# A change to a kernel

A Trainium2 kernel in raw Bass. Each change is traced through the code before it is run; then its result is given, and at the end why.

## The inputs

From the reference program:

~~~python
D_MODEL = 1024
BATCH = 1
SEQ = 512
DEPTH = 2
GRID_W = 64
CTX_LEN = 256
N_MIXERS = 2
N_HEADS = 16
HEAD_DIM = D_MODEL // N_HEADS
NA_KH = 8
NA_KW = 16
SWA_KV_HEADS = 4
SWA_GROUP = N_HEADS // SWA_KV_HEADS
SWA_WINDOW = 128
SWA_BLOCK = 128
D_FF = 4 * D_MODEL
ROPE_BASE = 10000.0
NORM_EPS = 1e-6
NEG_INF = -1e30
N_NA_LAYERS = (DEPTH + 1) // 2
N_SWA_LAYERS = DEPTH // 2
EPS = 1e-6
DA_HEADS = 8
DA_QK_DIM = 64
DA_V_DIM = 2 * DA_QK_DIM
DA_WIDTH = DA_HEADS * DA_V_DIM
Q_BLOCK = 128
ML_HEADS = 4
ML_QK_DIM = 128
ML_V_DIM = 256
ML_WIDTH = ML_HEADS * ML_V_DIM
ML_CHUNK = 128
CONV_WIDTH = 4
SG_GROUPS = 8
SG_CHUNK = 128
SG_WIDTH = 2 * D_MODEL
SG_GROUP_DIM = SG_WIDTH // SG_GROUPS
EVEN_SIZES = (
    DA_HEADS * 2 * DA_QK_DIM,
    DA_HEADS * 2 * DA_QK_DIM,
    DA_WIDTH,
    DA_WIDTH,
    2 * ML_HEADS * ML_QK_DIM,
    ML_WIDTH,
    ML_HEADS,
    ML_HEADS,
    ML_WIDTH,
    ML_WIDTH,
)
EVEN_IN = sum(EVEN_SIZES)
ODD_SIZES = (SG_WIDTH, SG_WIDTH, SG_WIDTH)
def setup_inputs(seed=0):
    out = dict(first_inputs(seed))
    for name, value in second_inputs(seed + 1).items():
        if name != "x":
            out[name + "_2"] = value
    return out
def setup_inputs(seed=0):
    import zlib
    import numpy as np
    out = dict(_drawn_inputs(seed))
    spreads = {}
    factors = {'g_mix': 8.0,
     'g_mlp': 2.837,
     'na_q_gain': 8.0,
     'na_k_gain': 8.0,
     'na_rpb': 8.0,
     'swa_q_gain': 8.0,
     'swa_k_gain': 8.0,
     'swa_sink': 8.0,
     'l0_b_igate_2': 64.0,
     'l0_conv_b_2': 28.59,
     'l0_lambda_q1_2': 18.622,
     'l0_lambda_k1_2': 3.608,
     'l0_lambda_q2_2': 3.496,
     'l0_lambda_k2_2': 200.0,
     'l1_sg_norm_g_2': 29.44,
     'l0_pre_g_2': 3.869,
     'l0_b_fgate_2': 3.567,
     'l0_da_head_g_2': 8.0,
     'l0_ml_head_g_2': 8.0,
     'l0_post_g_2': 6.79,
     'l1_pre_g_2': 4.105,
     'l1_b_spatial_2': 7.535,
     'l1_post_g_2': 7.058}
    for name, (base, spread) in spreads.items():
        noise = np.random.default_rng([zlib.crc32(name.encode()), seed]).standard_normal(out[name].shape)
        drawn = base * np.exp(spread * noise) if base else spread * noise
        out[name] = __import__('jax').numpy.asarray(drawn.astype(out[name].dtype))
    for name, factor in factors.items():
        out[name] = (out[name] * factor).astype(out[name].dtype)
    return out
~~~

## The kernel

This version passes the check below. Parts that the changes do not touch are left out, as marked.

~~~python
from contextlib import ExitStack
import numpy as np
import concourse.bass as bass
from concourse import mybir
ALU = mybir.AluOpType
ACT = mybir.ActivationFunctionType
F32 = mybir.dt.float32
F32R = mybir.dt.float32r
AX_X = mybir.AxisListType.X
P = 128
DM = 1024
KT = DM // P
LAT = 512
CTX = 256
TOK = LAT + CTX
HEADS = 16
DH = 64
PAIRS = HEADS // 2
# ... lines 19 to 23 left out
GRID_H, LOC = 8, 256
# ... lines 25 to 43 left out
CONST_COLS = [("ident", P), ("ones", P), ("halves", P), ("swap", P), ("cos", LAT), ("sin", LAT),
# ... lines 45 to 53 left out
        self.sem, self.base = sem, CREDIT
    def plan(self, before=(), body=(), rounds=0, after=()):
# ... lines 56 to 60 left out
    def at(self, name, i=None, back=0):
        before, body, after = self.parts
        if name in before:
            return self.base + before.index(name) + 1
        if name in after:
            return self.base + len(before) + len(body) * self.rounds + after.index(name) + 1
        const = self.base + len(before) + body.index(name) + 1 - back * len(body)
        return i * len(body) + const
    def so_far(self, i=None):
        before, body, _ = self.parts
# ... lines 71 to 83 left out
        before, body, _ = self.parts
# ... lines 85 to 110 left out
def allocate(nc, ctx):
# ... lines 112 to 116 left out
    m.sem = sem
# ... lines 118 to 125 left out
    m.cst = sb("cst_sb", [P, CST["swap"][1]])
# ... lines 127 to 130 left out
    m.bank = ctx.enter_context(nc.psum_tensor("bank", [P, 8, 512], F32))
# ... lines 132 to 135 left out
    m.A, m.D, m.G, m.E = (Steps(sem(x)) for x in
                          ("scalar_steps", "vector_steps", "gpsimd_steps", "tensor_steps"))
# ... lines 138 to 147 left out
    def spent(name, n):
        m.counted[name][1] += n
    m.shared, m.spent = shared, spent
# ... lines 151 to 156 left out
def cst(m, name):
    a, b = CST[name]
    return m.cst[:, a:b]
# ... lines 160 to 184 left out
        ins = eng.tensor_tensor(m.wl[:, s, w], m.raw[:, s, w], m.wh[:, s, w].bitcast(F32), ALU.subtract)
# ... lines 186 to 211 left out
def keep_busy(pe, m, out, n):
    for _ in range(n):
        pe.matmul(out, cst(m, "ones"), m.cst[:, 0:LAT], start=True, stop=True)
# ... lines 215 to 242 left out
class Stats:
# ... lines 244 to 262 left out
    def sum(self, pe, outs):
        pe.wait_ge(*self.added(5))
        for x, part in enumerate((self.acc, self.sq[0], self.sq[1])):
            if x:
                pe.wait_ge(*self.squared(5 + x))
            for out, cut in outs:
                ins = pe.matmul(out, cst(self.m, "ones"), cut(part), start=(x == 0), stop=(x == 2))
# ... lines 270 to 281 left out
class Norm:
# ... lines 283 to 299 left out
    def pe(self, pe):
        m, D = self.m, self.m.D
        pe.wait_ge(D.sem, D.at(f"n_add{KT - 1}"))
        for a, b, _ in spans(self.tok):
            ins = pe.matmul(m.lin[0][:, a:b], cst(m, "ones"), self.acc[:, a:b], start=True, stop=True)
# ... lines 305 to 312 left out
class Ahead:
    def __init__(self, m, first, second, slots):
# ... lines 315 to 317 left out
        for s in range(2):
            m.spent(f"ahead_in{s}", 16 * len(self.loads[s]))
        m.spent("ahead_hi", slots)
        m.spent("ahead_lo", slots)
# ... lines 322 to 342 left out
        ins = eng.tensor_tensor(m.wl[:, s, w], m.raw[:, s, w], m.wh[:, s, w].bitcast(F32), ALU.subtract)
# ... lines 344 to 353 left out
class Apply:
    def __init__(self, m, rstd, tok, gain, shift, tmp, by_columns=False):
# ... lines 356 to 359 left out
        for x in ("scaled", "high", "low"):
            m.spent("norm_" + x, len(self.items))
# ... lines 362 to 366 left out
    def act(self, act, first=0, last=None):
        m = self.m
        for n, (k, a, b, w) in list(enumerate(self.items))[first:last]:
# ... lines 370 to 426 left out
def prologue(nc, m):
    A, D, E = m.A, m.D, m.E
    FIRST = 8
    with ExitStack() as ctx:
# ... lines 431 to 445 left out
        with nc.Block() as block:
            @block.sync
            def _(sp):
                sp.dma_start(m.vec[:, :], m.in_vec).then_inc(vec_in, 16)
                sp.dma_start(m.cst[:, :], m.in_cst[:, 0:CST["swap"][1]]).then_inc(m.small_in, 16)
# ... lines 451 to 472 left out
            def _(pe):
# ... lines 474 to 486 left out
                pe.matmul(m.bank[:, 5, 0:2], cst(m, "ones"), m.misc[:, 2:4], start=True,
# ... lines 488 to 494 left out
            def _(dve):
# ... lines 496 to 508 left out
                dve.tensor_reduce(m.sel[:, :], cst(m, "ident").rearrange("p (g c) -> p c g", g=4)[:, 0:2, :], AX_X,
# ... lines 510 to 516 left out
                for n, (name, f) in enumerate((("q_na", DH ** -0.5), ("q_swa", DH ** -0.5),
# ... lines 518 to 544 left out
class Modulation:
# ... lines 546 to 553 left out
    def half(i, j):
        return (4 + 6 * i + j), 26 + 3 * i + (0, 0, 1, 2, 2, 1)[j], (0, 1, 0, 0, 1, 1)[j]
# ... lines 556 to 563 left out
        m, at = self.m, self.step
# ... lines 565 to 578 left out
    def turn(self, pe, out, place):
        for t in range(2):
            for x in range(2):
                q = (2 * t + x) * P
                ins = pe.transpose(out[:, q:q + P], self.acc[:, place, x, t * P:t * P + P], cst(self.m, "ident"))
# ... lines 584 to 592 left out
    def columns(self, pe, out, place):
        for t in range(2):
            for x in range(2):
                ins = pe.matmul(out[:, 2 * t + x:2 * t + x + 1], self.acc[:, place, x, t * P:t * P + P],
                                cst(self.m, "ones")[:, 0:1], start=True, stop=True)
        return ins
def mlp_stage(nc, m, layer, tok, rstd, first, second):
# ... lines 600 to 602 left out
    with ExitStack() as ctx:
# ... lines 604 to 642 left out
        with nc.Block() as block:
            @block.sync
            def _(sp):
                if ada:
# ... lines 647 to 650 left out
                    def modulation(i, j):
                        h, chunk, part = ada.half(i, j)
# ... lines 653 to 811 left out
            def _(dve):
# ... lines 813 to 840 left out
                def modulation(i, j):
                    h, chunk, part = ada.half(i, j)
# ... lines 843 to 847 left out
                def added(name, i, out, chunks):
                    dve.wait_ge(E.sem, E.at(name, i))
                    for x, c in enumerate(chunks):
# ... lines 851 to 908 left out
class Attention:
    def __init__(self, sb, m, units, s_sb, sink=None, kn="kn", v_step="e_v"):
        self.m, self.units, self.s_sb, self.sink, self.kn, self.v_step = m, units, s_sb, sink, kn, v_step
        n = len(units)
        self.n = n
        self.per = n // len({u["head"] for u in units})
# ... lines 915 to 919 left out
        for u in range(n):
# ... lines 921 to 927 left out
            e += [f"pt{u}"]
            self.order.append((f"pt{u}", (u + 1) % 2, "A"))
# ... lines 930 to 936 left out
    def near(self, u):
        return self.units[u]["near"]
# ... lines 939 to 949 left out
    def soft(self, act, i, u):
        m, A, st = self.m, self.m.A, self.stat[:, u, :]
        act.wait_ge(m.D.sem, m.D.at(("mn" if self.sink is not None else "m") + str(u), i))
        act.wait_ge(*self.two_back(m.E, "pt", u, i))
# ... lines 954 to 962 left out
    def act(self, act, i, banks, pt_copies, y_rows, yh, y_tok, between):
        m, A = self.m, self.m.A
        self.soft(act, i, 0)
        for u in range(self.n):
            if u + 1 < self.n:
                self.soft(act, i, u + 1)
            act.wait_ge(m.E.sem, m.E.at(f"pt{u}", i))
            own(act, A, i)
            for dst, src in pt_copies(u, m.lin[banks.buffer(f"pt{u}")]):
# ... lines 972 to 984 left out
        bank, st = m.lin[2 + u % 2], self.stat[:, u, :]
# ... lines 986 to 1045 left out
        bank, near = m.lin[2 + u % 2], self.near(u)
# ... lines 1047 to 1051 left out
    def pe(self, pe, i, banks, query, keys, weigh):
# ... lines 1053 to 1055 left out
        for u in range(self.n):
# ... lines 1057 to 1059 left out
            freed = banks.freed(f"pt{u}", i)
# ... lines 1061 to 1064 left out
            out = m.lin[banks.buffer(f"pt{u}")]
            for n, c in enumerate(cols):
                ins = pe.transpose(out[:, n * P:n * P + P], self.e[:, u % 2, c:c + P], cst(m, "ident"))
            ins.then_inc(*m.E.mark(f"pt{u}"))
# ... lines 1069 to 1076 left out
        ins = dve.scalar_tensor_tensor(out=m.h[:, n, a:b], in0=m.lin[buffer][:, a:b],
                                       scalar=m.mod[:, layer, gate, n, w:w + 1], in1=m.h[:, n, a:b],
                                       op0=ALU.mult, op1=ALU.add)
    ins.then_inc(*m.D.mark(f"e_{name}"))
PER_UNIT = ("scored", "turned", "weighed", "maxed", "exped", "copied", "inverted", "normed")
class Count:
    def __init__(self, sem, base=0):
        self.sem, self.base = sem, base
    def at(self, n):
        return self.sem, self.base + n
# ... lines 1087 to 1098 left out
def na_stage(nc, m):
    A, D, E = m.A, m.D, m.E
    QK, NEAR = 3, 4
    with ExitStack() as ctx:
# ... lines 1103 to 1109 left out
        e = sb("e", [P, 2, LOC + CTX])
        pt = sb("pt", [P, 2, LOC + CTX])
        stat = sb("stat", [P, 2, 16])
        norm = Apply(m, m.rstd, TOK, lambda k, w: m.gsc[:, 0, 0, k, w:w + 1],
                     lambda k, w: m.mod[:, 0, 0, k, w:w + 1],
                     [pt[:, 0, :], pt[:, 1, :], s_sb[:, :, :].rearrange("p h n -> p (h n)")], by_columns=True)
        after = Stats(m, (qkn[:, 0, 0, :], qkn[:, 0, 1, :]), qkn[:, 1, 0, :], m.rstd[:, :])
# ... lines 1117 to 1123 left out
        scored, turned, weighed, maxed, exped, copied, inverted, normed = (m.shared(n) for n in PER_UNIT)
# ... lines 1125 to 1137 left out
        fill = {f: n for n, f in enumerate(fills)}
        projected, summed_sq = (0, 1, 3), (2, 4, 5)
        chunk_at, c = {}, 8
        for n, at in ((3, (1, 3)), (4, (7,)), (5, (9,)), (6, (12,)), (7, (14,)), (8, (17,)), (9, (19,)), (10, (22,)),
                      (11, (24,)), (12, (27,)), (13, (29,)), (14, (32, 33)), (15, (34, 36))):
# ... lines 1143 to 1162 left out
        use = {x: n for n, x in enumerate(order)}
# ... lines 1164 to 1172 left out
        def half(hd):
            return slice(DH * hd, DH * hd + DH)
        WHOLE, UPPER, LOWER = slice(0, P), slice(0, DH), slice(DH, P)
# ... lines 1176 to 1186 left out
        with nc.Block() as block:
# ... lines 1188 to 1258 left out
            def _(act):
# ... lines 1260 to 1273 left out
                def rstd(i, p):
                    n = use["qk", i, summed_sq[p]]
                    act.wait_ge(*lin.ready(n))
                    act.activation(sq[:, p, :], lin.out(n), ACT.Ln, bias=m.misc[:, 0:1],
                                   scale=1.0 / DH).then_inc(lin.free[n % 2].sem)
# ... lines 1279 to 1295 left out
                def exps(G):
# ... lines 1297 to 1299 left out
                    if G:
                        act.wait_ge(*turned.at(G))
                    if t < NEAR:
# ... lines 1303 to 1305 left out
                        for hd in range(2):
                            ins = act.activation(e[:, hd, LOC:LOC + CTX], s[:, hd, LOC:LOC + CTX], ACT.Exp,
                                                 bias=st[:, 4 + hd:5 + hd], accum_out=st[:, 10 + hd:11 + hd])
                    else:
                        for hd in range(2):
                            for c in range(2):
                                q = 2 * hd + c
                                ins = act.activation(e[:, hd, c * CTX:c * CTX + CTX],
                                                     s[:, hd, c * CTX:c * CTX + CTX], ACT.Exp,
                                                     bias=st[:, 4 + q:5 + q], accum_out=st[:, 8 + q:9 + q])
                    ins.then_inc(exped.sem)
                def copy(G):
                    i, t = groups[G]
                    act.wait_ge(*turned.at(G + 1))
                    if G:
                        act.wait_ge(*weighed.at(G))
                    act.activation(pt[:, :, :], banks(G), ACT.Copy).then_inc(copied.sem)
                def high_y(G):
# ... lines 1324 to 1328 left out
                    else:
                        ins = act.activation(yh[:, i % 4, LAT:TOK], banks(G)[:, 0, 0:CTX], ACT.Copy)
# ... lines 1331 to 1345 left out
                for G, (i, t) in enumerate(groups):
# ... lines 1347 to 1377 left out
            def _(dve):
                def normalise_qk(i, p):
# ... lines 1380 to 1384 left out
                    else:
                        for x in range(2):
                            y, c = qk_part(i, p)[:, x, :], slice(x * CTX, x * CTX + CTX)
# ... lines 1388 to 1390 left out
                def maximum(G):
# ... lines 1392 to 1404 left out
                    dve.tensor_reduce(st[:, 2:4], s[:, :, LOC:LOC + CTX], AX_X, ALU.max, negate=True)
# ... lines 1406 to 1413 left out
                def normalise(G):
# ... lines 1415 to 1417 left out
                    if t < NEAR:
# ... lines 1419 to 1422 left out
                        for hd in range(2):
                            x = e[:, hd, local(t).start:LOC + CTX]
                            ins = dve.tensor_scalar(x, x, st[:, 12 + hd:13 + hd], None, ALU.mult)
                    else:
                        dve.reciprocal(st[:, 12:16], st[:, 8:12]).then_inc(inverted.sem)
                        dve.wait_ge(*inverted.at(G + 1))
                        for q in range(4):
                            x = e[:, q // 2, q % 2 * CTX:q % 2 * CTX + CTX]
                            ins = dve.tensor_scalar(x, x, st[:, 12 + q:13 + q], None, ALU.mult)
                    ins.then_inc(normed.sem)
                def low_y(G):
# ... lines 1434 to 1438 left out
                    else:
                        hi, lo = (y[:, i % 4, LAT:TOK] for y in (yh, yl))
                        o = banks(G)[:, 0, 0:CTX]
                    dve.tensor_tensor(lo, o, hi.bitcast(F32), ALU.subtract).then_inc(set_free.sem)
                def gated(j, x):
# ... lines 1444 to 1446 left out
                    for u in range(3):
# ... lines 1448 to 1454 left out
                        else:
                            for k in (2 * x, 2 * x + 1):
                                ins = dve.scalar_tensor_tensor(
                                    out=m.h[:, k, LAT:TOK], in0=lin.out(n)[:, k % 2 * CTX:k % 2 * CTX + CTX],
# ... lines 1459 to 1466 left out
                for G, (i, t) in enumerate(groups):
# ... lines 1468 to 1499 left out
            def _(pe):
# ... lines 1501 to 1517 left out
                def qk(i, p):
# ... lines 1519 to 1525 left out
                    for x in ((p,) if p < 2 else (0, 1)):
                        a, b = (0, LAT) if p < 2 else (LAT, TOK)
                        o = out if p < 2 else out[:, x * CTX:x * CTX + CTX]
# ... lines 1529 to 1535 left out
                def sums(i, p):
# ... lines 1537 to 1539 left out
                    pe.matmul(lin.out(n), cst(m, "halves"), sq[:, p, :], start=True, stop=True).then_inc(lin_done.sem)
# ... lines 1541 to 1553 left out
                def output(j, x):
# ... lines 1555 to 1560 left out
                    for u in range(3):
                        n = use["wo", j, 3 * x + u]
                        pe.wait_ge(*lin.before(n))
                        for k in ((2 * x + u,) if u < 2 else (2 * x, 2 * x + 1)):
                            a, b = (0, LAT) if u < 2 else (LAT, TOK)
                            o = lin.out(n) if u < 2 else lin.out(n)[:, k % 2 * CTX:k % 2 * CTX + CTX]
# ... lines 1567 to 1572 left out
                def scores(G):
# ... lines 1574 to 1580 left out
                    if t < NEAR:
                        c = slice(t * P, t * P + P)
                        a, b = (GRID_H * x for x in NA_KEYS[t])
                        for o, keys in ((local(t), slice(a, b)), (slice(LOC, LOC + CTX), slice(LAT, TOK))):
                            for hd in range(2):
                                r = half(hd)
                                ins = pe.matmul(s[:, hd, o], q[r, c], k[r, keys], start=True, stop=True)
                    else:
                        for c in range(2):
                            for hd in range(2):
                                r = half(hd)
                                ins = pe.matmul(s[:, hd, c * CTX:c * CTX + CTX], q[r, LAT + c * P:LAT + c * P + P],
                                                k[r, LAT:TOK], start=True, stop=True)
                    ins.then_inc(scored.sem)
                def turn(G):
# ... lines 1596 to 1598 left out
                    for hd in range(2):
                        if t < NEAR:
                            for b, ((x, y), _, _) in enumerate(LOCAL[t]):
                                pe.transpose(s[0:y - x, hd, b * P:b * P + P], e[:, hd, x:y], cst(m, "ident"))
                            for x in (LOC, LOC + P):
                                ins = pe.transpose(s[:, hd, x:x + P], e[:, hd, x:x + P], cst(m, "ident"))
                        else:
                            for b in range(2):
                                for c in range(2):
                                    o = (2 * b + c) * P
                                    ins = pe.transpose(s[:, hd, o:o + P],
                                                       e[:, hd, c * CTX + b * P:c * CTX + b * P + P], cst(m, "ident"))
                    ins.then_inc(turned.sem)
                def weigh(G):
                    i, t = groups[G]
                    s, vp = banks(G), v[:, i // 2 % 2, :, i % 2 * P:i % 2 * P + P]
                    pe.wait_ge(*copied.at(G + 1))
# ... lines 1616 to 1618 left out
                    if t < NEAR:
                        blocks = [(tile, keys) for _, tile, keys in LOCAL[t]] + [(4, WHOLE), (5, WHOLE)]
                        for b, (tile, keys) in enumerate(blocks):
                            for hd in range(2):
                                r = half(hd)
                                ins = pe.matmul(s[r, 0, 0:P], vp[keys, tile, r], pt[keys, hd, b * P:b * P + P],
                                                start=(b == 0), stop=(b == 3))
                    else:
                        for b in range(2):
                            for hd in range(2):
                                r = half(hd)
                                ins = pe.matmul(s[r, 0, 0:CTX], vp[:, 4 + b, r], pt[:, hd, b * CTX:b * CTX + CTX],
# ... lines 1631 to 1641 left out
                for G, (i, t) in enumerate(groups):
# ... lines 1643 to 1685 left out
        for name in PER_UNIT:
            m.spent(name, len(groups))
    finish_stage(m, 3 * PAIRS, 0)
    return after
def key_loads(m, at):
    out = []
    for g in range(KV_HEADS):
        part = slice(g % 2 * DH, g % 2 * DH + DH)
# ... lines 1694 to 1696 left out
def swa_stage(nc, m, rstd_u):
    A, D, E = m.A, m.D, m.E
    TILES, PRE = 4, N_ADA + 3 * PAIRS + 32
    with ExitStack() as ctx:
        sb = scratch(nc, ctx, m)
        v = sb("v", [P, 6, KV_HEADS * DH])
# ... lines 1703 to 1708 left out
        e = sb("e", [P, 2, 3 * P + 1 + CTX])
        pt = sb("pt", [P, 3, LAT])
        stat = sb("stat", [P, 2, 16])
        norm = Apply(m, rstd_u, TOK, lambda k, w: m.gsc[:, 1, 0, k, w:w + 1],
                     lambda k, w: m.mod[:, 1, 0, k, w:w + 1], [pt[:, n, :] for n in range(3)] + [e[:, n, 0:LAT] for n in range(2)])
        after = late_stats(m)
# ... lines 1715 to 1723 left out
        scored, turned, weighed, maxed, exped, copied, inverted, normed = (m.shared(n) for n in PER_UNIT)
# ... lines 1725 to 1734 left out
        fill = {f: n for n, f in enumerate(fills)}
        slot = {f: n % 2 for n, f in enumerate(fills)}
# ... lines 1737 to 1754 left out
        use = {x: n for n, x in enumerate(order)}
# ... lines 1756 to 1759 left out
        units = [(i, t) for i in range(PAIRS) for t in range(TILES)]
# ... lines 1761 to 1765 left out
        def width(f, p):
            return CTX if f[0] == "kk" and p else LAT
        def key_half(g, hd, cols):
            return kt[half(hd), g // 2 * 2 + (g % 2 ^ hd), cols]
# ... lines 1770 to 1777 left out
        def half(hd):
            return slice(DH * hd, DH * hd + DH)
# ... lines 1780 to 1782 left out
        def context_scores(s, t, hd):
            return s[:, hd, CTX:LAT] if near(t)[2] == CTX else s[:, 2, hd * CTX:hd * CTX + CTX]
        with nc.Block() as block:
            @block.sync
            def _(sp):
                def load(f):
# ... lines 1789 to 1795 left out
                    else:
                        for g in range(KV_HEADS):
                            sp.dma_start(m.raw[:, s, g * KT * DH:(g + 1) * KT * DH],
                                         m.stream[PRE + 3 * g + 1, :, KT * P:KT * (P + DH)]).then_inc(
# ... lines 1800 to 1814 left out
            def _(pool):
                for n, f in list(enumerate(fills))[2:]:
# ... lines 1817 to 1820 left out
            def _(act):
# ... lines 1822 to 1832 left out
                    act.activation(sq_of(f, p), out, ACT.Square).then_inc(squared.sem)
                    act.activation(x_of(f, p), out, ACT.Copy,
                                   scale=col(m, f[0][0] + "_swa")).then_inc(lin.free[n % 2].sem)
                def rstd(f, p):
                    n = use[f + (total_of[p],)]
                    act.wait_ge(*lin.ready(n))
                    t = sq_of(f, p)
                    act.activation(t, lin.out(n)[:, 0:width(f, p)], ACT.Ln, bias=m.misc[:, 0:1], scale=1.0 / DH).then_inc(
                        lin.free[n % 2].sem)
                    act.wait_ge(*lin.read(n))
                    act.activation(t, t, ACT.Exp, scale=-0.5).then_inc(rstd_done.sem)
                def spread_keys(j):
                    act.wait_ge(*roped.at(item["kk", j] + 2))
                    act.activation(kt[half(0), 2 * j + 1, :], kt[half(1), 2 * j, :], ACT.Copy)
                    act.activation(kt[half(1), 2 * j + 1, :], kt[half(0), 2 * j, :], ACT.Copy).then_inc(spread.sem)
                def values(p):
                    n = use["vv", 0, p]
                    act.wait_ge(*lin.ready(n))
                    act.wait_ge(*roped.at(2))
                    act.activation(v[:, 2 * p:2 * p + 2, :].rearrange("p t n -> p (t n)"), lin.out(n),
                                   ACT.Copy).then_inc(lin.free[n % 2].sem)
                def exps(G):
                    i, t = units[G]
# ... lines 1856 to 1862 stand in the diff
                    for hd in range(2):
                        ins = act.activation(e[:, hd, 3 * P + 1:3 * P + 1 + CTX], context_scores(s, t, hd), ACT.Exp,
                                             bias=st[:, 4 + hd:5 + hd], accum_out=st[:, 10 + hd:11 + hd])
                    ins.then_inc(exped.sem)
# ... lines 1867 to 1881 stand in the diff
                    act.activation(yh[:, i % 4, t * P:t * P + P], banks(G)[:, 2, 0:P], ACT.Copy).then_inc(y_high.sem)
                norm.act(act, 0, KT + 2)
                square(("q", 0), 0)
                square(("q", 0), 1)
                norm.act(act, KT + 2)
                square(("kk", 0), 0)
                rstd(("q", 0), 0)
                high(("vv", 0))
                square(("kk", 0), 1)
                rstd(("q", 0), 1)
                rstd(("kk", 0), 0)
                values(0)
                rstd(("kk", 0), 1)
                spread_keys(0)
                values(1)
                exps(0)
                values(2)
                for G, (i, t) in enumerate(units):
                    b = beside[i]
                    copy(G)
                    if G + 1 < len(units):
                        exps(G + 1)
                    if t == 0 and b[0] in ("kk", "q"):
# ... lines 1905 to 1925 left out
            def _(dve):
# ... lines 1927 to 1943 left out
                def maximum(G):
                    i, t = units[G]
# ... lines 1946 to 1954 left out
                    c = s[:, 0:2, CTX:LAT] if w == CTX else s[:, 2, :].rearrange("p (h n) -> p h n", h=2)
# ... lines 1956 to 1965 left out
                def normalise(G):
                    i, t = units[G]
# ... lines 1968 to 1973 left out
                    for hd in range(2):
                        y = e[:, hd, 3 * P - w:3 * P + 1 + CTX]
                        ins = dve.tensor_scalar(y, y, st[:, 12 + hd:13 + hd], None, ALU.mult)
                    ins.then_inc(normed.sem)
                def low_y(G):
                    i, t = units[G]
# ... lines 1980 to 1997 left out
                for G, (i, t) in enumerate(units):
                    b = beside[i]
                    if G + 1 < len(units):
# ... lines 2001 to 2009 left out
                    if G + 1 < len(units):
# ... lines 2011 to 2026 left out
            def _(pe):
# ... lines 2028 to 2071 left out
                def sums(f, p):
# ... lines 2073 to 2075 left out
                    pe.matmul(lin.out(n)[:, 0:width(f, p)], cst(m, "halves"), sq_of(f, p), start=True, stop=True).then_inc(lin_done.sem)
                def swaps(f, p):
# ... lines 2078 to 2080 left out
                    pe.matmul(lin.out(n), cst(m, "swap"), x_of(f, p), start=True, stop=True).then_inc(lin_done.sem)
                def values(p):
# ... lines 2083 to 2088 left out
                    for a in range(2):
                        o = lin.out(n)[:, a * CTX:a * CTX + CTX].rearrange("p (g n) -> p g n", g=KV_HEADS)
# ... lines 2091 to 2109 left out
                def scores(G):
                    i, t = units[G]
                    s, g = banks(G), i // 2
                    a, b, w, _ = near(t)
                    if t == 0:
                        pe.wait_ge(*(roped.at(i % 2 + 1) if g == 0 else roped.at(item["q", g] + i % 2 + 1)))
                        if i % 4 == 0:
                            pe.wait_ge(*spread.at(i // 4 + 1))
                    q, c = qt[:, g % 2, i % 2, :], slice(t * P, t * P + P)
                    A_, B_ = half(0), half(1)
                    pe.matmul(s[:, 0, 0:w], q[A_, c], key_half(g, 0, slice(a, b)), start=True, stop=True)
                    pe.matmul(s[:, 1, 0:w], q[B_, c], key_half(g, 1, slice(a, b)), start=True, stop=True)
                    if w == CTX:
                        pe.matmul(context_scores(s, t, 0), q[A_, c], key_half(g, 0, slice(LAT, TOK)), start=True, stop=True)
                        pe.matmul(context_scores(s, t, 1), q[B_, c], key_half(g, 1, slice(LAT, TOK)), start=True,
                                  stop=True).then_inc(scored.sem)
                    else:
                        if G >= 2:
                            pe.wait_ge(*set_free[G % 2].at(G // 2))
                        pe.matmul(context_scores(s, t, 0), q[A_, c], key_half(g, 0, slice(LAT, TOK)), start=True,
                                  stop=True).then_inc(first_ctx.sem)
                        pe.wait_ge(*first_ctx.at(2 * i + (t == 2) + 1))
                        pe.matmul(context_scores(s, t, 1), q[B_, c], key_half(g, 1, slice(LAT, TOK)), start=True,
                                  stop=True).then_inc(scored.sem)
                def turn(G):
                    i, t = units[G]
                    s, w = banks(G), near(t)[2]
# ... lines 2137 to 2144 stand in the diff
                    ins.then_inc(turned.sem)
                def weigh(G):
# ... lines 2147 to 2153 stand in the diff
                        pe.wait_ge(*lin.read(use["vv", 0, 1]))
# ... lines 2155 to 2160 stand in the diff
                                :, 2, hd * CTX + (k - n) * P:hd * CTX + (k - n + 1) * P]
                            ins = pe.matmul(s[half(hd), 2, 0:P], v[:, tile, g * DH:g * DH + DH], p, start=(k == 0),
                                            stop=(k == n + 1))
                    ins.then_inc(weighed.sem)
                keep_busy(pe, m, lin.out(0), 2)
                queries_first()
                keys(0, 0)
                sums(("q", 0), 0)
                swaps(("q", 0), 0)
                keys(0, 1)
                sums(("q", 0), 1)
                swaps(("q", 0), 1)
                sums(("kk", 0), 0)
                swaps(("kk", 0), 0)
                values(0)
                sums(("kk", 0), 1)
                values(1)
                scores(0)
                scores(1)
                values(2)
                for G, (i, t) in enumerate(units):
                    b = beside[i]
                    turn(G)
                    if t < 2 and b[0] == "q":
                        queries(b[1], t)
                    if t < 2 and b[0] == "kk":
                        keys(b[1], t)
                    if t == 2 and b[0] in ("kk", "q"):
                        swaps(b, 0)
                        sums(b, 1)
                    if t == 3 and b[0] == "q":
                        swaps(b, 1)
                    if b[0] == "wo" and i in (3, 5):
                        output(b[1], 2 * t)
                        output(b[1], 2 * t + 1)
                    if b[0] == "wo" and i in (6, 7):
                        output(b[1], 4 * (i - 6) + t)
                    weigh(G)
                    if t == 1 and b[0] in ("kk", "q"):
                        sums(b, 0)
                    if G + 2 < len(units):
                        scores(G + 2)
                for k in range(KT):
                    output(3, k)
# ... lines 2205 to 2211 stand in the diff
    dve.wait_ge(m.E.sem, m.E.at(name, i))
    own(dve, m.D, i)
    dve.tensor_tensor(m.y[:, n, :], m.lin[buffer][:, 0:LAT], m.y[:, n, :],
                      ALU.add).then_inc(*m.D.mark(f"e_{name}"))
def diff_stage(nc, m, rstd_u):
    A, D, E = m.A, m.D, m.E
    H, TILES, PRE = 8, 4, N_ADA + 3 * PAIRS + 32 + 3 * KV_HEADS + 32
    m.y = m.ctx.enter_context(nc.sbuf_tensor("y_sum", [P, KT, LAT], F32))
    with ExitStack() as ctx:
        sb = scratch(nc, ctx, m)
        causal = sb("causal", [P, LAT])
        qk = sb("qk", [P, 2, 2, LAT])
        v = sb("v", [P, 2, TILES, 2 * P])
        z, gate = sb("z", [P, 2, LAT]), sb("gate", [P, 2, LAT])
        s_sb, e, pt = sb("s", [P, 2, LAT]), sb("e", [P, 2, LAT]), sb("pt", [P, LAT])
        stat = sb("stat", [P, 2, 8])
        o, sq = sb("o", [P, LAT]), sb("sq", [P, LAT])
        yh, yl = sb("y_hi", [P, 4, LAT], F32R), sb("y_lo", [P, 4, LAT], F32R)
        norm = Apply(m, rstd_u, LAT, lambda k, w: col(m, "pre0")[:, k:k + 1], None,
                     [t[:, n, :] for t in (z, gate) for n in range(2)])
        def count(name):
            return Count(m.sem("diff_" + name))
        chunk_in = [count("chunk_in0"), count("chunk_in1")]
# ... lines 2235 to 2237 left out
        scored, turned, weighed, maxed, exped, copied, inverted, normed = (m.shared(n) for n in PER_UNIT)
# ... lines 2239 to 2254 left out
        fill = {f: n for n, f in enumerate(fills)}
# ... lines 2256 to 2272 left out
        use = {x: n for n, x in enumerate(order)}
# ... lines 2274 to 2276 left out
        for n, f in list(enumerate(fills))[2:]:
            total[n % 2] += 16 * (1 if f[0] == "qk" else 2)
            landings[f] = total[n % 2]
        units = [(i, t) for i in range(H) for t in range(TILES)]
# ... lines 2281 to 2286 left out
        def half(c):
            return slice(DH * c, DH * c + DH)
        with nc.Block() as block:
# ... lines 2290 to 2323 left out
            def _(act):
# ... lines 2325 to 2330 left out
                def query(i):
                    n = use["q", i]
                    act.wait_ge(*lin.ready(n))
                    act.activation(qk[:, i % 2, 0, :], lin.out(n), ACT.Copy, scale=DH ** -0.5).then_inc(
# ... lines 2335 to 2351 left out
                def exps(G):
                    i, t = units[G]
                    st, w = stat[:, G % 2, :], (t + 1) * P
                    act.wait_ge(*maxed.at(G + 1))
                    if G:
                        act.wait_ge(*turned.at(G))
# ... lines 2358 to 2361 left out
                def copy(G):
                    i, t = units[G]
                    act.wait_ge(*turned.at(G + 1))
                    if G:
                        act.wait_ge(*weighed.at(G))
                    act.activation(pt[:, 0:(t + 1) * P], banks(G)[:, 0, 0:(t + 1) * P], ACT.Copy).then_inc(copied.sem)
# ... lines 2368 to 2397 left out
                for G, (i, t) in enumerate(units):
# ... lines 2399 to 2402 left out
                    if G + 1 < len(units):
# ... lines 2404 to 2452 left out
            def _(dve):
                def maximum(G):
                    i, t = units[G]
# ... lines 2456 to 2465 left out
                def combine(G):
                    i, t = units[G]
# ... lines 2468 to 2509 left out
                for G, (i, t) in enumerate(units):
# ... lines 2511 to 2516 left out
                    if G + 1 < len(units):
# ... lines 2518 to 2549 left out
            def _(pe):
# ... lines 2551 to 2601 left out
                def sums(i):
# ... lines 2603 to 2605 left out
                    pe.matmul(lin.out(n), cst(m, "ones"), sq[:, :], start=True, stop=True).then_inc(lin_done.sem)
# ... lines 2607 to 2618 left out
                def scores(G):
                    i, t = units[G]
# ... lines 2621 to 2624 left out
                    for c in range(2):
                        r = half(c)
# ... lines 2627 to 2629 left out
                def turn(G):
                    i, t = units[G]
                    pe.wait_ge(*normed.at(G + 1))
                    for b in range(t + 1):
                        ins = pe.transpose(banks(G)[:, 0, b * P:b * P + P], e[:, 0, b * P:b * P + P], cst(m, "ident"))
                    ins.then_inc(turned.sem)
                def weigh(G):
                    i, t = units[G]
                    pe.wait_ge(*copied.at(G + 1))
# ... lines 2639 to 2643 left out
                    for b in range(t + 1):
                        ins = pe.matmul(o_bank(i)[:, t * P:t * P + P], v[:, i // 2 % 2, b, i % 2 * P:i % 2 * P + P],
                                        pt[:, b * P:b * P + P], start=(b == 0), stop=(b == t))
# ... lines 2647 to 2653 left out
                for G, (i, t) in enumerate(units):
# ... lines 2655 to 2691 left out
                    if G + 2 < len(units):
# ... lines 2693 to 2700 left out
        for name in PER_UNIT:
            m.spent(name, len(units))
# ... lines 2703 to 2707 left out
def mlstm_stage(nc, m, loaded):
    A, D, E = m.A, m.D, m.E
    H, NC, PRE = 4, LAT // P, N_ADA + 3 * PAIRS + 32 + 3 * KV_HEADS + 32 + 24
    with ExitStack() as ctx:
# ... lines 2712 to 2763 left out
        fill = {f: n for n, f in enumerate(fills)}
# ... lines 2765 to 2777 left out
        use = {y: n for n, y in enumerate(order)}
# ... lines 2779 to 2785 left out
        with nc.Block() as block:
            @block.sync
            def _(sp):
# ... lines 2789 to 2792 left out
                for n, (kind, i) in enumerate(fills):
# ... lines 2794 to 2949 left out
            def _(dve):
# ... lines 2951 to 3065 left out
                for a in (0, 32):
                    ins = dve.tensor_copy(pick[a:a + H, :, :],
                                          cst(m, "ident")[a:a + H, a:a + H][:, :, None].broadcast_to([H, H, P]))
# ... lines 3069 to 3162 left out
            def _(pe):
# ... lines 3164 to 3198 left out
                def gate_columns():
# ... lines 3200 to 3203 left out
                    for a, src in enumerate((gi, gf)):
                        for c in range(NC):
                            at = (a * NC + c) * H
                            pe.transpose(lin.out(n)[:, at:at + H], src[:, c * P:c * P + P], cst(m, "ident")[0:H, 0:H])
# ... lines 3208 to 3211 left out
                def keys_turned(i):
# ... lines 3213 to 3215 left out
                    for c in range(NC):
                        t = slice(c * P, c * P + P)
                        ins = pe.transpose(lin.out(n)[:, t], qk[:, 1, t], cst(m, "ident"))
# ... lines 3219 to 3255 left out
                def sums(i):
# ... lines 3257 to 3259 left out
                    for j in range(2):
                        ins = pe.matmul(lin.out(n), cst(m, "ones"), sq[:, 2 * j:2 * j + 2, :], start=(j == 0), stop=(j == 1))
# ... lines 3262 to 3310 left out
        for s in range(2):
            m.spent(f"chunk_in{s}", 16 * len(range(2 + s, len(fills), 2)))
        for name in ("chunk_hi", "chunk_lo"):
            m.spent(name, len(fills) - 1)
        m.spent("lin_done", len(order) - 1)
        for b in range(8):
            m.spent(f"lin_free{b}", len(range(b, len(order) - 1, 8)))
        for name, n in (("small", 48), ("squared", H), ("rooted", H), ("z_act", 2 * H), ("y_done", H), ("y_high", H)):
            m.spent(name, n)
    finish_stage(m, 5 * H, 0)
    return post
def odd_stage(nc, m, post0, out):
    NC, G, GD, PRE = LAT // P, 8, 256, N_ADA + 3 * PAIRS + 32 + 3 * KV_HEADS + 32 + 24 + 20
    with ExitStack() as ctx:
# ... lines 3325 to 3350 left out
        fill = {f: n for n, f in enumerate(fills)}
# ... lines 3352 to 3357 left out
        use = {x: n for n, x in enumerate(order)}
# ... lines 3359 to 3367 left out
        with nc.Block() as block:
# ... lines 3369 to 3558 left out
            def _(pe):
# ... lines 3560 to 3562 left out
                def values(h):
# ... lines 3564 to 3569 left out
                    for x in range(2):
                        ks = range(x * KT // 2, (x + 1) * KT // 2)
                        if h:
                            pe.wait_ge(*lower(2 * h + x))
                        if h == 0:
                            for k in ks:
# ... lines 3576 to 3580 left out
                        else:
                            for c in range(NC):
# ... lines 3583 to 3585 left out
                                for k in ks:
# ... lines 3587 to 3623 left out
                for k in range(KT):
                    pe.wait_ge(*squared.at(k + 1))
                    ins = pe.matmul(lin.out(use["sum",]), cst(m, "ones"), sq[k], start=(k == 0), stop=(k == KT - 1))
# ... lines 3627 to 3668 left out
def weight_stream(x):
# ... lines 3670 to 3687 left out
    for g in range(KV_HEADS):
        a, b, kv = 4 * DH * g, 4 * DH * (g + 1), DM + DH * g
        out.append(columns(w, [(a, b)]))
        out.append(np.concatenate([columns(w, [(kv, kv + DH), (kv, kv + DH)]),
                                   columns(w, [(kv + KV_HEADS * DH, kv + KV_HEADS * DH + DH)])], axis=1))
# ... lines 3693 to 3712 left out
    for n, c in enumerate(out):
        whole[n, :, 0:c.shape[1]] = c
    return whole
def vectors(x):
# ... lines 3717 to 3720 left out
    def padded(*cols):
        out = np.zeros((P, len(cols)), np.float32)
        for n, a in enumerate(cols):
# ... lines 3724 to 3742 left out
def constants():
    p = np.arange(P)
    ident = np.eye(P)
    halves = (p[:, None] // DH == p[None, :] // DH)
# ... lines 3747 to 3752 left out
    where = np.where((p % DH // 32)[:, None] == 0, (t // GRID_W)[None, :], (t % GRID_W)[None, :])
# ... lines 3754 to 3759 left out
    parts = dict(ident=ident, ones=np.ones((P, P)), halves=halves, swap=swap, cos=np.cos(ang),
# ... lines 3761 to 3770 left out
    both = np.concatenate([full[:, :, 1:15], full[:, :, 0:14]], axis=1)
    return np.ascontiguousarray(both.reshape(HEADS, P, 14 * GRID_W), np.float32)
def kernel(**inputs):
# ... lines 3774 to 3779 left out
    for at, cols in ((0, w[:, 0:4]), (32, w[:, 4:8])):
        w_gate[:, :, at:at + 4] = cols.reshape(KT, P, 4).transpose(1, 0, 2)
    w_gate = w_gate.reshape(P, KT * P)
    arrays = {
        "stream": weight_stream(x),
        "vec": vectors(x),
        "cst": constants(),
# ... lines 3787 to 3793 left out
    ins = [nc.dram_tensor(n, a.shape, mybir.dt.from_np(a.dtype), kind="ExternalInput").ap()
           for n, a in arrays.items()]
# ... lines 3796 to 3800 left out
~~~

## The check

Each version is built for the chip and then run in the instruction-level simulator with its race detector on. The run must end, and the outputs must be finite and agree with the reference within bounds. A version can fail by a data race, a semaphore race, a deadlock, NaN or inf, wrong values, a read of memory that it has not written, or a refusal by the build. The simulator fills memory that was never written with NaN and refuses most reads of bytes that still belong to an earlier tile.

## Change 1, to the kernel above

~~~diff
--- before.py
+++ after.py
@@ -1856,7 +1856,7 @@
                     s, st, w = banks(G), stat[:, G % 2, :], near(t)[2]
                     act.wait_ge(*maxed.at(G + 1))
                     if G:
-                        act.wait_ge(*turned.at(G))
+                        act.wait_ge(*turned.at(2 * G))
                     for hd in range(2):
                         act.activation(e[:, hd, 3 * P - w:3 * P + 1], s_sb[:, hd, 3 * P - w:3 * P + 1], ACT.Exp,
                                        bias=st[:, 4 + hd:5 + hd], accum_out=st[:, 8 + hd:9 + hd])
@@ -1867,15 +1867,13 @@
                 def copy(G):
                     i, t = units[G]
                     s, w = banks(G), near(t)[2]
-                    act.wait_ge(*turned.at(G + 1))
+                    act.wait_ge(*turned.at(2 * G + (2 if w == CTX else 1)))
                     if G:
                         act.wait_ge(*weighed.at(G))
-                    if w == CTX:
-                        ins = act.activation(pt[:, 0:2, :], s[:, 0:2, :], ACT.Copy)
-                    else:
-                        act.activation(pt[:, 0:2, 0:w], s[:, 0:2, 0:w], ACT.Copy)
-                        ins = act.activation(pt[:, 2, :], s[:, 2, :], ACT.Copy)
-                    ins.then_inc(copied.sem)
+                    act.activation(pt[:, 0:2, 0:w], s[:, 0:2, 0:w], ACT.Copy).then_inc(copied.sem)
+                    act.wait_ge(*turned.at(2 * G + 2))
+                    c = (pt[:, 0:2, CTX:LAT], s[:, 0:2, CTX:LAT]) if w == CTX else (pt[:, 2, :], s[:, 2, :])
+                    act.activation(*c, ACT.Copy).then_inc(copied.sem)
                 def high_y(G):
                     i, t = units[G]
                     act.wait_ge(*weighed.at(G + 1))
@@ -2137,8 +2135,10 @@
                     pe.wait_ge(*normed.at(G + 1))
                     for hd in range(2):
                         for b in range(w // P):
-                            pe.transpose(s[:, hd, b * P:b * P + P], e[:, hd, 3 * P - w + b * P:4 * P - w + b * P],
-                                         cst(m, "ident"))
+                            ins = pe.transpose(s[:, hd, b * P:b * P + P],
+                                               e[:, hd, 3 * P - w + b * P:4 * P - w + b * P], cst(m, "ident"))
+                    ins.then_inc(turned.sem)
+                    for hd in range(2):
                         for b in range(2):
                             ins = pe.transpose(context_scores(s, t, hd)[:, b * P:b * P + P],
                                                e[:, hd, 3 * P + 1 + b * P:4 * P + 1 + b * P], cst(m, "ident"))
@@ -2147,7 +2147,7 @@
                     i, t = units[G]
                     s, g = banks(G), i // 2
                     a, b, w, _ = near(t)
-                    pe.wait_ge(*copied.at(G + 1))
+                    pe.wait_ge(*copied.at(2 * G + 1))
                     if w == CTX and G >= 2:
                         pe.wait_ge(*set_free[G % 2].at(G // 2))
                     if G == 0:
@@ -2155,6 +2155,8 @@
                         pe.wait_ge(*lin.read(use["vv", 0, 2]))
                     n = w // P
                     for k in range(n + 2):
+                        if k == n:
+                            pe.wait_ge(*copied.at(2 * G + 2))
                         tile = a // P + k if k < n else 4 + k - n
                         for hd in range(2):
                             p = pt[:, hd, k * P:k * P + P] if k < n or w == CTX else pt[
@@ -2205,7 +2207,7 @@
                 after.sum(pe, [(m.bank[:, 2, :], lambda t: t)])
                 keep_busy(pe, m, m.bank[:, 3, :], 2)
         for name in PER_UNIT:
-            m.spent(name, len(units))
+            m.spent(name, len(units) * (2 if name in ("turned", "copied") else 1))
     finish_stage(m, 3 * KV_HEADS, 0)
     return after
 def add_y(dve, m, buffer, n, name, i):
~~~

### Trace

1. The diff, hunk by hunk.
- `exps`: the guard on reusing `e` becomes `turned.at(2 * G)`.
- `copy`: the first wait is `turned.at(2 * G + (2 if w == CTX else 1))`. The copy is split into a local part into `pt[:, 0:2, 0:w]` and a context part (`pt[:, 0:2, CTX:LAT]` or `pt[:, 2, :]`), and each part increments `copied`.
- `turn`: the local transposes of both heads come first and increment `turned`. The context transposes follow and increment it again.
- `weigh`: the first wait is `copied.at(2 * G + 1)`. A wait `copied.at(2 * G + 2)` is added at `k == n`.
- Tail: `turned` and `copied` are spent at twice `len(units)`.

2. Tile widths. In `scores`, the `else` branch (w not CTX) waits on `first_ctx.at(2 * i + (t == 2) + 1)`. That counts two such units per pair, and the `(t == 2)` term makes them t = 1 and t = 2. The units with w = CTX = 256 are then t = 0 and t = 3. In the other case w is 3P = 384, which agrees with the `3 * P - w` offset into `e` and with the context living in bank 2. So n = w // P is 2 or 3. `units` has 8 * 4 = 32 entries.

3. Do the `turned` values add up? PE increments it twice per unit, so unit 0 gives 1, 2, unit 1 gives 3, 4, unit 16 gives 33, 34 and unit 31 gives 63, 64. `exps(G)` waits for 2G, which is all transposes of unit G-1. For G = 1 that is 2, for G = 16 it is 32 and for G = 31 it is 62. `exps(1)` is issued after `copy(0)`, and PE reaches 2 in `turn(0)` without needing `exps(1)`. That closes with the first hunk.

4. Do the `copied` values add up? ACT makes two increments per unit, so unit G ends at 2G + 2. `weigh(G)` waits for 2G + 1 and then for 2G + 2 at k = n. For G = 0 these are 1 and 2, for G = 16 they are 33 and 34, and for G = 31 they are 63 and 64. `copy(G)` needs `turned` up to 2G + 2, and PE issues both groups in `turn(G)` before `weigh(G)`. No cycle forms. The tail spends 64 on each, so the base for `diff_stage` matches. Each semaphore is incremented by one engine only. The Trainium skill's PSUM page says matmuls complete in program order and that the ScalarE queue is strict FIFO. Any wait on these two counts in the left-out DVE lines cannot be judged here.

5. Is the split in `turn` safe against the first copy? With w = 256, context transposes write `s[:, hd, CTX:LAT]`, in the same banks 0 and 1 that the local copy reads. The copy waits for `turned.at(2 * G + 2)` in that case, so PE has finished both groups. With w = 384 the local copy starts at 2G + 1 and reads banks 0 and 1 of the set, while the context transposes write bank 2: `s[:, 2, hd * CTX:hd * CTX + CTX]`. The banks differ, so this pair is separated.

6. Is the content of `pt` complete where it is read? For w = 256, k = 0, 1 read `pt[:, hd, 0:256]`, written by the first copy. k = 2, 3 read `pt[:, hd, 256:512]`, written by the second and read after the wait at k = 2. For w = 384, k = 0..2 read `pt[:, hd, 0:384]`, from the first copy. k = 3, 4 read `pt[:, 2, hd * 256 + (k - 3) * 128 ...]`, from the second copy and after the wait at k = 3. The SBUF reads are ordered. The two operands of each second copy have equal shapes: [128, 2, 256] against [128, 2, 256], and [128, 512] against [128, 512].

7. Is the output of `weigh` safe against the second copy? The output is `s[half(hd), 2, 0:P]`, with `start=(k == 0)`. It is in bank 2 of the set for every width.
- w = 256: after `copied` reaches 2G + 1, ACT may still be reading `s[:, 0:2, CTX:LAT]`, in banks 0 and 1. PE writes bank 2. The banks are disjoint, and the copy touches nothing there.
- w = 384: the second copy reads `s[:, 2, :]`, all 512 columns of bank 2. The first matmuls of `weigh` write columns 0:128 of that same bank on partitions 0-63 and 64-127. The only thing holding them is `pe.wait_ge(*copied.at(2 * G + 1))`, which the first copy satisfies.

8. Following unit G = 1 (i = 0, t = 1, w = 384) by hand.
- PE, `turn(1)`: local transposes into banks 0 and 1, `turned` = 3. Context transposes into bank 2, `turned` = 4.
- ACT, `copy(1)`: waits for 3, and for `weighed.at(1)`. It copies banks 0 and 1, `copied` = 3. It waits for 4 and starts `pt[:, 2, :]` from `s[:, 2, :]`.
- PE, `weigh(1)`: waits for `copied` = 3 and issues k = 0, hd = 0: `s[0:64, 2, 0:128]` with `start=True`.
- The wait for `copied` = 4, which would order PE after the read of bank 2, is met only at k = n = 3, after six matmuls into that bank.

9. Does some other line order the two? The `set_free` wait in `weigh` applies only when `w == CTX and G >= 2`. The `lin.read` waits for the value projection are prerequisites on other banks, not on the second copy. The fill work printed between `turn(1)` and `weigh(1)` for t = 1 is `queries` or `keys`, which does not wait for `copied.at(4)`. The second copy has only its own `copied` increment and then whatever ACT does later; `weighed.at(2)` is produced by this same `weigh(1)`, so nothing from `high_y(1)` can hold PE back. The old code incremented `copied` only after the copy of `s[:, 2, :]`, and that ordering is gone.

10. What this does to data. Bank 2 columns 0:128 hold the transposed weights of head 0 over the first context block. A matmul landing first overwrites them before ACT reads them, and the values would be wrong. The Trainium skill's PSUM page also says that a TensorE write and a ScalarE access to the same bank and quadrant at once raise `PSUM_COLLISION`. Both are the same unordered pair, in every unit with t = 1 or t = 2.

11. Remaining places. `scores(G + 2)` comes after `weigh(G)` on PE, which has passed `copied.at(2 * G + 2)`, so the overwriting of banks 0 and 1 is ordered after both copies. `copy(G + 1)` waits for `weighed.at(G + 1)` before rewriting `pt`. `e` is rewritten only after both transposes groups of the unit before. These close.

12. Weighing. Counts, spends and `pt` reads are consistent, and w = 256 units are safe. The fault is in the w = 384 units, first at G = 1: an unordered ACT read of `s[:, 2, :]` against a PE write of `s[half(hd), 2, 0:P]`. The lack of order holds on every schedule, and the race detector should meet it before any comparison of values. Wrong values are the second possibility. Deadlock is unlikely, since each wait is met. The forecast is a data race.

Verdict before the run: it fails with a data race (chance of passing: 3 in 100).

### Result

The version failed with a data race.

~~~text
PsumBankConflict: PSUM bank conflict (core 0): PE WRITE(bank) and the earlier Activation READ(bank) both use PSUM bank 7, partitions 0-31, and nothing orders them: the earlier instruction is Activation instruction #595 and engine PE is only synchronized with Activation instructions through #594.
Prior Instruction I-8710 : ACT Activation wait:S[late_turned]>=44 out=[dt.float32@pt_4_set+1024:[[1536, 128], [1, 512]]] in=[dt.float32@bank_set+3584:[[4096, 128], [1, 512]], 0, 1, 0] func=ActivationFunctionType.Copy  update:S[late_copied]++1
Current Instruction I-10355 :  PE Matmult wait:S[late_copied]>=43 out=[dt.float32@bank_set+3584:[[4096, 64], [1, 128]]] in=[dt.float32@pt_4_set:[[1536, 128], [1, 128]], dt.float32@v_4_set:[[1536, 128], [1, 64]]] start_tensor_calc=True stop_tensor_calc=False tile_size=(128, 64) tile_position=(0, 0) 
~~~

## Trying a fix

Steps 7 to 9 found this fault. It is G = 1 with both counts based at 40: the Activation copy of bank 7 waits for `late_turned` 44, while the PE matmul into partitions 0-31 waits only for `late_copied` 43, so 44 is missing.

~~~diff
--- before.py
+++ after.py
@@ -2148,5 +2148,5 @@
                     s, g = banks(G), i // 2
                     a, b, w, _ = near(t)
-                    pe.wait_ge(*copied.at(2 * G + 1))
+                    pe.wait_ge(*copied.at(2 * G + (1 if w == CTX else 2)))
                     if w == CTX and G >= 2:
                         pe.wait_ge(*set_free[G % 2].at(G // 2))
~~~

For w = 384, PE now reaches bank 2 only after both copies, so the pair is ordered. The w = 256 units keep the early start, because their output bank is not one the second copy reads. No count changes, and `copy(G)` needs nothing from `weigh(G)`, so no deadlock arises. The remaining risk is a left-out wait on `turned` or `copied` with the old numbering, which seems small. Chance of passing: 93 in 100.

The patched version passed the check.

The run confirms that the hunk is enough for the simulator's check; the patched version was not run on a chip. It cures the fault. For w = 384 it gives up the overlap of the six local matmuls with the second copy, and the wait at `k == n` becomes redundant there. The first copy of a w = 384 unit still starts on the first `turned` count. The w = 256 units keep what change 1 gave them: their first copy waits for both `turned` counts, and `weigh` starts after that copy.

## Why change 1 failed

The deciding rule is on the Trainium skill's PSUM page: two engines on one bank and quadrant must be ordered, whichever columns they touch. Before the change, `copy` made its only increment after its last PSUM read, and `weigh` waited for that increment before its first matmul. A chip would be exposed to `PSUM_COLLISION`, wrong reads or overwritten weights (not run).

The trace in hindsight. The forecast of a data race was right. Steps 7 and 8 decided it, and they hold. The trace's counts at G = 1 are relative to the base; with a base of 40 they agree with the message. Step 2 inferred the widths from `first_ctx` because `near` is left out, and the message confirms a unit whose second copy takes all 512 columns of the set's bank 2. Step 4 left open the DVE waits on `turned` and `copied`. Their lines stay unprinted, but the patched version passed with the same doubled counts and spends, so no such wait made the check fail.

To carry over. When one completion count for a PSUM copy is split in two, check every bank and quadrant that the consumer touches between its waits for the two counts against those that the second copy still reads, the consumer's output included. Where they meet, the wait for the first count is not enough: the two must be ordered, as the raised wait does here, or kept in different banks or quadrants.
